# A change to a kernel

A Trainium2 kernel in raw Bass. Each change is traced through the code before it is run; then its result is given, and at the end why.

## The inputs

From the reference program:

~~~python
D_MODEL = 1024
BATCH = 1
SEQ = 1024
DEPTH = 2
DEC_BATCH = 8
DEC_SEQ = 4
PAST_LEN = 8192
PAGE_SIZE = 128
MIX_W = D_MODEL
N_MIXERS = 4
BRANCH_W = MIX_W // N_MIXERS
S5_CH = 16
S5_GROUPS = BRANCH_W // S5_CH
S5_STATE = 64
HGRN_HEADS = 4
HGRN_DK = 64
HGRN_DV = BRANCH_W // HGRN_HEADS
MLSTM_HEADS = 4
MLSTM_DH = BRANCH_W // MLSTM_HEADS
RET_HEADS = 4
RET_DK = 32
RET_DV = BRANCH_W // RET_HEADS
ROPE_BASE = 10000.0
CHUNK = 64
EPS = 1e-6
LOGI_PAD = -1e30
PROJ_SIZES = (
    BRANCH_W, BRANCH_W,
    HGRN_HEADS * HGRN_DK, HGRN_HEADS * HGRN_DK, BRANCH_W, BRANCH_W,
    BRANCH_W, BRANCH_W, BRANCH_W, BRANCH_W, MLSTM_HEADS, MLSTM_HEADS, BRANCH_W,
    RET_HEADS * RET_DK, RET_HEADS * RET_DK, BRANCH_W, BRANCH_W,
)
D_IN = sum(PROJ_SIZES)
kernel_name = 'hymba_style_s5_hgrn2_mlstm_retnet_step'
~~~

The reference program's inputs, by name, type and shape:

~~~text
x_prompt: float32 [1, 1024, 1024]
x_sample: float32 [8, 4, 1024]
state_s5_re: float32 [2, 8, 16, 64]
state_s5_im: float32 [2, 8, 16, 64]
state_hgrn: float32 [2, 8, 4, 64, 64]
state_mlstm_C: float32 [2, 8, 4, 64, 64]
state_mlstm_n: float32 [2, 8, 4, 64]
state_mlstm_m: float32 [2, 8, 4]
state_ret: float32 [2, 8, 4, 32, 64]
norm_w: float32 [2, 1024]
w_in: float32 [2, 1024, 3592]
w_out: float32 [2, 1024, 1024]
final_norm_w: float32 [1024]
s5_lambda_re: float32 [2, 16, 64]
s5_lambda_im: float32 [2, 16, 64]
s5_B_re: float32 [2, 16, 64, 16]
s5_B_im: float32 [2, 16, 64, 16]
s5_C_re: float32 [2, 16, 16, 64]
s5_C_im: float32 [2, 16, 16, 64]
s5_D: float32 [2, 256]
s5_log_dt: float32 [2, 16]
s5_w_glu: float32 [2, 256, 256]
hgrn_lb_logits: float32 [2, 256]
mlstm_b_i: float32 [2, 4]
mlstm_b_f: float32 [2, 4]
~~~

## The kernel

This version passes the check below. Parts that the changes do not touch are left out, as marked.

~~~python
from contextlib import ExitStack
import numpy as np
import concourse.bass as bass
from concourse import mybir
F32 = mybir.dt.float32
F32R = mybir.dt.float32r
U8 = mybir.dt.uint8
ALU = mybir.AluOpType
ACT = mybir.ActivationFunctionType
AX = mybir.AxisListType.X
P = 128
D = 1024
KT = D // P
SEQ, DEPTH, NB, DSEQ = 1024, 2, 8, 4
PAST = 8192
HALF = SEQ // 2
TS = NB * DSEQ
W = HALF + TS
WP = HALF + P
CH = 128
NCH = HALF // CH
WC = 264
# ... lines 23 to 33 left out
BLOCK = {b[0]: b for b in BLOCKS}
# ... lines 35 to 39 left out
    def inc(self, key):
        assert key in self.value and key not in self.fired, (self.name, key)
        self.fired.add(key)
        return self.sem, self.unit
    def at(self, key):
        return self.sem, self.value[key]
class Chain:
    def __init__(self, nc, ctx, name):
        self.sem, self.n = ctx.enter_context(nc.semaphore(name)), 0
    def inc(self):
        self.n += 1
        return self.sem, 1
    def now(self):
        return self.sem, self.n
class Bank:
    def __init__(self, nc, ctx, name, uses, tensor):
        self.t = tensor
        self.full = Signal(nc, ctx, name + "_full", uses)
        self.free = Signal(nc, ctx, name + "_free", uses)
    def claim(self, pe, key):
        i = self.full.keys.index(key)
        if i:
            pe.wait_ge(*self.free.at(self.full.keys[i - 1]))
def pieces_of_block(n, name):
    odd = n % 2
    kinds = ([(j, m) for j in range(2) for m in range(1 + odd)] if BLOCK[name][3] == "ch"
             else [(t,) for t in range(NCH + odd)])
    return [(n, name) + k for k in kinds]
def weave(a, b):
# ... lines 69 to 75 stand in the diff
        return out
    a, b = groups(a), groups(b)
    out, i, j = [], 0, 0
    while i < len(a) or j < len(b):
        if j >= len(b) or (i < len(a) and i * len(b) <= j * len(a)):
            out += a[i]
            i += 1
        else:
            out += b[j]
            j += 1
    return out
def long_piece(k):
    return BLOCK[k[1]][3] == "ch" and k[0] % 2 == 0
def make_plan(parts):
    passes = range(2 * DEPTH)
    def project(n, br, after=None):
# ... lines 92 to 102 left out
    def mix(n, br):
        if br not in parts:
            return []
        cs, out = range(NCH + n % 2), []
        if br == "hg":
            out += [((br, n, 0), x) for x in ("A0", "AX", "A1")]
            for c in cs:
                more = c + 1 in cs
                out += [((br, n, c), "B0")]
                out += [((br, n, c + 1), "A0")] * more
                out += [((br, n, c), "P")]
                out += [((br, n, c + 1), "AX")] * more
                out += [((br, n, c), "Q")]
                out += [((br, n, c - 1), "D")] * (c > 0)
                out += [((br, n, c), "I")] * (c == NCH)
                out += [((br, n, c), "C")]
                out += [((br, n, c + 1), "A1")] * more
                out += [((br, n, c), "N")]
                out += [((br, n, c), "S")] * (c == NCH)
            out += [((br, n, cs[-1]), "D")]
            return out
        for c in cs:
            out.append(((br, n, c), "B0"))
            if c:
                out.append(((br, n, c - 1), "D"))
            out += [((br, n, c), "I")] * (c == NCH)
            out += [((br, n, c), "C"), ((br, n, c), "N")]
            out += [((br, n, c), "S")] * (c == NCH)
        return out + [((br, n, cs[-1]), "D")]
    def norm(n):
        return [(("norm", n), t) for t in range(NCH + n % 2)]
    def outs(n):
        return [(("out", n), (n, b, t)) for b in range(4) for t in range(NCH + n % 2)]
    def s5set(l):
        return [(("s5set", l), x) for x in ("e", "v", "w", "s")] if "s5" in parts else []
    def s5(n, stages):
        return [(("s5", n), x) for x in stages] if "s5" in parts else []
# ... lines 140 to 144 left out
    plan = first + weave(project(0, "hg", {"hg_f": [(("hgpre", 0), None)]}), s5set(0)[:2]) + head[:k] + s5set(0)[2:]
    head = head[k:]
    filler = []
    for n in passes:
# ... lines 149 to 151 left out
        half = project(n, "s5", {"s5_x": s5(n, "u")})
        if n + 1 in passes:
            plan += weave(mix(n, "rt"), half + norm(n + 1))
            plan += weave(s5(n, "wysgz"), project(n + 1, "hg", {"hg_f": [(("hgpre", n + 1), None)]}))
# ... lines 156 to 168 stand in the diff
DLEV = [16, 8, 4, 2, 1]
DB = 32
CONST = {}
def constants():
# ... lines 173 to 192 left out
    at, cols = 0, []
    for k, a in parts.items():
        a = np.asarray(a, np.float32)
        full = np.zeros((P, a.shape[1]), np.float32)
# ... lines 197 to 209 left out
    for half in range(2):
# ... lines 211 to 218 left out
def trunk_kernel(nc, inp, out, parts=("hg", "ml", "rt", "s5")):
    plan = make_plan(parts)
    ctx = ExitStack()
    with ctx:
        def sb(name, shape, dt=F32):
            return ctx.enter_context(nc.sbuf_tensor(name, shape, dt))
        def signal(name, keys, unit=1):
            return Signal(nc, ctx, name, keys, unit)
        def tiles_of(n):
            return range(NCH + n % 2)
        def chunk_len(c):
            return CH if c < NCH else TS
        def cols(c):
            return slice(c * CH, c * CH + chunk_len(c))
        def outs_of(n):
            return [(n, b, t) for b in range(4) for t in tiles_of(n)]
        steps = list(dict.fromkeys(s for s, _ in plan))
        norm_tiles = [(s[1], t) for s in steps if s[0] == "norm" for t in tiles_of(s[1])]
        final_tiles = [("final", t) for t in range(2 * NCH + 1)]
        all_tiles = norm_tiles + final_tiles
        tslot = {k: i % 2 for i, k in enumerate(all_tiles)}
# ... lines 240 to 242 left out
        w_loads, proj_uses = [], []
        for s, part in plan:
            if s[0] == "norm":
                proj_uses += [("norm", s[1], part, g) for g in range(2)]
            elif s[0] == "proj" and part[0] == "mm":
                if part[1] == pieces_of_block(*s[1:])[0]:
                    w_loads.append(s[1:])
                proj_uses.append(part[1])
            elif s[0] == "out":
# ... lines 252 to 257 stand in the diff
        oslot = {k: i % 3 for i, k in enumerate(out_pieces)}
        last_piece = {b: [k for k in pieces if k[:2] == b][-1] for b in in_blocks}
        mixes = [s for s in steps if s[0] in ("hg", "ml", "rt")]
# ... lines 261 to 263 left out
        def mix_rows(br, n):
            if br == "hg" and n % 2:
                return [8, 9]
            return {"s5": [0, 1], "hg": [2, 3], "ml": [4, 5], "rt": [6, 7]}[br]
        def mix_order(n):
# ... lines 269 to 275 stand in the diff
                score_keys += [s + (i,) for i in range(4)]
            elif s[0] == "s5" and part == "w":
                score_keys.append(s + (0,))
                upd_keys += [s + ("w",)] * odd
# ... lines 280 to 303 left out
        psum = ctx.enter_context(nc.psum_tensor("psum", [P, 8, 512], F32))
        PB = [Bank(nc, ctx, f"proj{i}", [k for k in proj_uses if bank_of[k] == i], psum[:, i, :]) for i in range(3)]
        scores = Bank(nc, ctx, "scores", score_keys, psum[:, 3:5, :])
        outb = Bank(nc, ctx, "outb", mixes, psum[:, 5, :])
        aux = Bank(nc, ctx, "aux", aux_keys, psum[:, 6, :])
        upd = Bank(nc, ctx, "upd", upd_keys, psum[:, 7, :])
        const = sb("const", [P, inp["c_packed"].shape[1]])
        cm = sb("cm", [P, inp["c_masks"].shape[1]], U8)
        def C(name):
# ... lines 313 to 327 stand in the diff
        mv = sb("mv", [P, 4, 2])
        rs = sb("rs", [P, 4])
        ST = sb("ST", [P, 4, CH])
        STs = sb("STs", [TS, 4, TS])
# ... lines 332 to 341 left out
        hq2 = sb("hq2", [P, 2, 2 * W])
        D32 = sb("D32", [P, 4, DB])
# ... lines 344 to 348 left out
        class Carve:
            def __init__(self, name, size):
                self.t, self.at, self.size, self.name = sb(name, [P, size]), 0, size, name
            def take(self, *shape, rows=P):
# ... lines 353 to 362 left out
        R1.at = 0
        hq, hk, hcum = R1.take(2 * W), R1.take(2 * W), R1.take(2 * W)
        hv, hgate = R1.take(5, 256), R1.take(5, 256)
        at = R1.at
        E = R1.take(10, 2 * CH)
        R1.at = at
        hf, hu = R1.take(2 * W), R1.take(2 * W)
        R1.at = 0
        rq, rk = R1.take(4, W), R1.take(W)
        rv, rgate = R1.take(5, 256), R1.take(5, 256)
        at = R1.at
        rtab, rtmp = R1.take(4, W), R1.take(2, HALF)
        R1.at = at
        xt, normw = R1.take(2, D), R1.take(D)
# ... lines 377 to 380 left out
        G_, SP_, M_, WK_, A_ = range(5)
        R2.at = 0
# ... lines 383 to 385 left out
        at = R2.at
        ct = [R2.take(8 * 9 * 16) for _ in range(2)]
        R2.at = at
        cWT = R2.take(8, 2, P)
        cK = cW.rearrange("p r q s c -> p (r q s c)")[0:16, :].rearrange("p (g x) -> p g x", g=16)
        R2.at = 0
        ux, U = R2.take(2, W), R2.take(16, 72)
        sG = R2.take(2, 8, 64)
        at = R2.at
        sX, sE = R2.take(2, 8, 65), R2.take(2, 8, 64)
        R2.at = at
        yT = R2.take(2, W)
        R2.at = at + 8 * 65 * 2 + 1024
        sMx = R2.take(16 * P)
        sWT, sT = sMx.rearrange("p (q r x) -> p q r x", q=8, r=2), sMx.rearrange("p (g x) -> p g x", g=16)
        at = R2.at
        sV = R2.take(2, 8, P)
        R2.at = at
        stmp = [R2.take(8, 64) for _ in range(2)]
        R2.at = at
        yg = R2.take(2, W)
        R2.at = at + 2048
# ... lines 408 to 416 left out
        s5c = sb("s5c", [P, DEPTH, 3, 8])
        s5v = sb("s5v", [P, 26, 16])
        s5i = sb("s5i", [P, 16], mybir.dt.int32)
        s5x = sb("s5x", [P, 2, 8])
# ... lines 421 to 427 left out
        yd = nc.dram_tensor("yd", (256, W), F32, kind="Internal").ap()
        vexp = [QE.rearrange("p l a t -> p (l a t)")[0:TS, 768 + 512 * i:1280 + 512 * i] for i in range(2)]
# ... lines 430 to 435 stand in the diff
            if n >= 2:
                return x_rows(x1, n, t)
            return x_rows(inp["x_prompt"][0], n, t) if t < NCH else inp["x_sample"].rearrange("b s d -> (b s) d")
        const_in = signal("const_in", ["packed"], 16)
        small_in = signal("small_in", ["masks", "b_i", "b_f"], 16)
        row_in = signal("row_in", ["re", "im", "dt", "lb", "D"], 16)
# ... lines 442 to 453 stand in the diff
        th_keys = [k for k in pieces if BLOCK[k[1]][4] == "av"]
        th_done = signal("th_done", th_keys)
        xo_in = [signal(f"xo_in{s}", [k for k in out_pieces if oslot[k] == s], 16) for s in range(3)]
        xo_sum = signal("xo_sum", out_pieces)
        xo_out = [signal(f"xo_out{s}", [k for k in out_pieces if oslot[k] == s], 16) for s in range(3)]
        rot_done = signal("rot_done", range(2 * DEPTH))
        ml_clear = signal("ml_clear", range(2 * DEPTH))
        tab_in = signal("tab_in", range(2 * DEPTH), 16)
        pool_done = Chain(nc, ctx, "pool_done")
        act_done = Chain(nc, ctx, "act_done")
        dve_done = Chain(nc, ctx, "dve_done")
# ... lines 465 to 489 left out
        m_out = signal("m_out", [(l, i) for l in range(DEPTH) for i in range(2)], 16)
        ss_in = signal("ss_in", [m + (i,) for m in samples for i in range(ss_parts[m[0]])], 16)
        ss_new = signal("ss_new", samples)
        ss_out = signal("ss_out", [m + (i,) for m in samples for i in range(ss_parts[m[0]])], 16)
        last_prompt = [m for m in mixes if m[1] % 2 and m[2] == NCH - 1]
        ps_parts = {"hg": 4, "ml": 8, "rt": 1}
        ps_out = signal("ps_out", [m + (i,) for m in last_prompt for i in range(ps_parts[m[0]])], 16)
# ... lines 497 to 505 left out
        s5_in = {i: signal(f"s5_in_{i}", s5n, 16) for i in ("E", "W", "G", "T", "V", "Y")}
# ... lines 507 to 516 left out
        s5_dve = signal("s5_dve", [s + (i,) for s in s5n for i in ("skip", "cube", "gelu", "mixed")])
        s5_out = signal("s5_out", [s + (i, b) for s in s5n if s[1] % 2 for i in range(2) for b in "dp"], 16)
# ... lines 519 to 524 left out
        def before(keys, key, back=1):
            i = keys.index(key)
            return keys[i - back] if i >= back else None
# ... lines 528 to 542 left out
        def by_chunk(buf, j, at, ln, rows=slice(0, P)):
# ... lines 544 to 551 left out
        def weight_columns(k):
# ... lines 553 to 556 left out
            return inp["w_in"][l][:, c0:c0 + width], width
        @block.sync
        def _(sp):
# ... lines 560 to 566 stand in the diff
                if prev is not None:
                    if prev in final_tiles:
# ... lines 569 to 579 stand in the diff
            sp.dma_start(dt_pairs, inp["s5_log_dt"].rearrange("l (q a) -> (l q) a", a=2)).then_inc(*row_in.inc("dt"))
            sp.dma_start(param_rows[0:16, 0, :], inp["s5_lambda_re"].rearrange("l (q a) p -> (l q) (a p)", a=2)).then_inc(*row_in.inc("re"))
            sp.dma_start(param_rows[0:16, 1, :], inp["s5_lambda_im"].rearrange("l (q a) p -> (l q) (a p)", a=2)).then_inc(*row_in.inc("im"))
            sp.dma_start(param_rows[0:4, 3, :], inp["hgrn_lb_logits"].rearrange("l (j p) -> (l j) p", p=P)).then_inc(*row_in.inc("lb"))
            sp.dma_start(param_rows[0:4, 4, :], inp["s5_D"].rearrange("l (j p) -> (l j) p", p=P)).then_inc(*row_in.inc("D"))
            sp.dma_start(const[:, :], inp["c_packed"]).then_inc(*const_in.inc("packed"))
            load_x((0, 0))
            sp.dma_start(cm_wide, inp["c_masks"]).then_inc(*small_in.inc("masks"))
            sp.dma_start(gb[:, 0:2], inp["mlstm_b_i"].rearrange("l h -> h l")).then_inc(*small_in.inc("b_i"))
            sp.dma_start(gb[:, 2:4], inp["mlstm_b_f"].rearrange("l h -> h l")).then_inc(*small_in.inc("b_f"))
            norm_weights(0)
            load_x((0, 1))
            for k in w_loads[:2]:
                src, width = weight_columns(k)
# ... lines 594 to 597 left out
            for s, part in plan:
# ... lines 599 to 694 left out
                elif s[0] == "proj" and part == ("mm", pieces_of_block(*s[1:])[0]):
                    n = s[1]
                    if s[2] == "ml_ifg" and n % 2:
                        if n // 2:
                            sp.wait_ge(*pre_dve.at(("mlpre", n - 2, 0)))
                        sp.dma_start(m0[:, :], inp["state_mlstm_m"][n // 2].rearrange("b h -> h b")).then_inc(*m_in.inc(n // 2))
                    if s[2] == "rt_qk":
                        m = [m for m in hg_mixes if m[1] == n]
                        if m:
                            sp.wait_ge(*y_done.at(m[-1]))
# ... lines 705 to 710 stand in the diff
                    sp.dma_start(out["d_mlstm_m"][l].rearrange("b h -> h b"),
                                 rows[:, M_, HALF + DSEQ - 1:W:DSEQ]).then_inc(*m_out.inc((l, 0)))
                    sp.dma_start(out["p_mlstm_m"][l].rearrange("b h -> h b"), rows[:, M_, HALF - 1:HALF]).then_inc(*m_out.inc((l, 1)))
                elif s in samples and part in ("B0", "D"):
                    l = s[1] // 2
                    i = samples.index(s)
                    if i and part == "B0":
                        prev = samples[i - 1]
                        sp.wait_ge(*ss_out.at(prev + (ss_parts[prev[0]] - 1,)))
# ... lines 720 to 753 left out
                elif s[0] == "out":
# ... lines 755 to 758 left out
                    if prev is not None:
                        sp.wait_ge(*xo_out[slot].at(prev))
                    c = slice(k[1] * 256, (k[1] + 1) * 256)
                    sp.dma_start(xo[0:chunk_len(k[2]), slot, :], x_src(n, k[2])[:, c]).then_inc(*xo_in[slot].inc(k))
                    for kk in ([ks[i - 2]] if i >= 2 else []) + (ks[-2:] if i == len(ks) - 1 else []):
                        sp.wait_ge(*xo_sum.at(kk))
# ... lines 765 to 790 stand in the diff
            blocks = list(in_blocks)
            def split_low():
                b = blocks.pop(0)
                prev = before(in_blocks, b, 2)
                if prev is not None:
                    pool.wait_ge(*PB[bank_of[last_piece[prev]]].full.at(last_piece[prev]))
                pool.wait_ge(*whi_done.at(b))
                width = BLOCK[b[1]][2]
                for g in range(4):
                    ks = slice(2 * g, 2 * g + 2)
                    nc.gpsimd.tensor_tensor(wlo[:, hslot[b], ks, 0:width], wraw[:, wslot[b], ks, 0:width],
                                            whi[:, hslot[b], ks, 0:width].bitcast(F32), ALU.subtract).then_inc(*wlo_done.inc(b + (g,)))
# ... lines 803 to 808 stand in the diff
            for s, part in plan:
                if s[0] == "norm":
                    if part == 0:
# ... lines 812 to 819 left out
                    nc.gpsimd.tensor_scalar(rs[0:T, :], mv[0:T, :, 1], EPS if s[0] == "rt" else 4 * EPS, 4.0,
                                            ALU.add, ALU.mult).then_inc(*pool_done.inc())
# ... lines 822 to 826 left out
        def _(act):
            act.wait_ge(*pool_setup.at("all"))
            blocks = list(in_blocks)
            def split_high():
# ... lines 831 to 836 left out
                nc.scalar.activation(whi[:, hslot[b], :, 0:width], wraw[:, wslot[b], :, 0:width], ACT.Copy).then_inc(*whi_done.inc(b))
            loads = list(w_loads[2:])
            def load_until(i):
                while loads and len(w_loads) - len(loads) <= i:
                    k = loads.pop(0)
                    prev = before(w_loads, k, 2)
                    if prev[1] == "wo":
                        act.wait_ge(*PB[bank_of[(prev[0], prev[2], tiles_of(prev[0])[-1])]].full.at((prev[0], prev[2], tiles_of(prev[0])[-1])))
                    else:
                        act.wait_ge(*whi_done.at(prev))
                        act.wait_ge(*wlo_done.at(prev + (3,)))
# ... lines 848 to 858 stand in the diff
                                     accum_out=ssq[0:r, tslot[k]:tslot[k] + 1]).then_inc(*ssq_done.inc(k))
            act.wait_ge(*row_in.at("D"))
            nc.scalar.activation(param_rows[0:16, 2, :].rearrange("p (a x) -> p a x", a=2), dt_pairs.rearrange("p (a o) -> p a o", o=1).broadcast_to([16, 2, 64]),
# ... lines 862 to 864 left out
            nc.scalar.activation(s5v[:, 0:3, :], aux.t[:, 0:48].rearrange("p (k x) -> p k x", k=3), ACT.Copy).then_inc(*params.inc("s5"))
            nc.scalar.activation(s5d[:, :, :], aux.t[:, 52:56].rearrange("p (l j) -> p l j", l=DEPTH), ACT.Copy).then_inc(*params.inc("D"))
            act.wait_ge(*params.at("D"))
# ... lines 868 to 872 left out
            def take_piece(k):
                n, name = k[:2]
                bank = PB[bank_of[k]]
# ... lines 876 to 917 left out
                elif name == "s5_x":
                    hi = min(at + ln, HALF)
                    parts_ = [(at, hi, 8, 0)] + [(HALF, W, DSEQ, HALF)] * (at + ln > HALF)
                    for a, e, tau, base in parts_:
                        size = HALF if base == 0 else TS
                        dst = ux[:, k[2], base:base + size].rearrange("p (t b) -> p t b", t=tau)[:, :, (a - base) // tau:(e - base) // tau]
# ... lines 924 to 927 left out
            for s, part in plan:
                if s[0] == "norm":
# ... lines 930 to 939 left out
                    for g in range(2):
                        u = ("norm", n, t, g)
                        act.wait_ge(*PB[bank_of[u]].full.at(u))
# ... lines 943 to 945 left out
                if s[0] == "proj" and part == ("mm", pieces_of_block(*s[1:])[0]):
                    load_until(w_loads.index(s[1:]) + 1)
                if split_after(s, part):
# ... lines 949 to 954 stand in the diff
                    take_piece(part[1])
                elif s[0] == "s5set" and part == "p2":
# ... lines 957 to 961 left out
                    act.wait_ge(*act_done.now())
                    nc.scalar.activation(cs, ph, ACT.Sin, scale=-0.5, bias=C("halfpi")).then_inc(*vec_act.inc("sin"))
                elif s[0] == "s5set" and part == "e":
                    l = s[1]
                    act.wait_ge(*aux.full.at(s + ("C",)))
                    for ri in range(2):
                        for f in range(2):
                            for a in range(2):
                                src = aux.t[64 * a:64 * a + 64, (2 * ri + f) * P:(2 * ri + f + 1) * P].rearrange("p (q a c) -> p q a c", q=4, a=2)[:, :, a, :]
# ... lines 971 to 973 left out
                elif s[0] == "s5set" and part == "w":
# ... lines 975 to 979 left out
                    for r in range(2):
                        act.wait_ge(*scores.full.at(s + (2 + r,)))
                        for a in range(2):
                            dst = cK.rearrange("p (q a) x -> p q a x", a=2)[:, 4 * r:4 * r + 4, a, :]
# ... lines 984 to 1133 left out
                elif s in mixes and part == "D":
                    br, n, c = s
                    T = chunk_len(c)
                    mk_ = s + ("mixed",)
                    act.wait_ge(*aux.full.at(mk_))
# ... lines 1139 to 1144 stand in the diff
            keep_phase = []
            def settle():
                dve.wait_ge(*dve_done.now())
# ... lines 1148 to 1152 left out
            nc.vector.tensor_tensor(lb[:, 4:6], lb[:, 0:2], mx, ALU.subtract).then_inc(*dve_done.inc())
            nc.vector.tensor_tensor(lb[:, 6:8], lb[:, 2:4], mx, ALU.subtract).then_inc(*lb_done.inc("diff"))
# ... lines 1155 to 1161 left out
            nc.vector.tensor_copy(cm[:, :], cm_wide).then_inc(*dve_done.inc())
            nc.vector.tensor_tensor(lb[:, 0:2], lb[:, 6:8], mx, ALU.mult).then_inc(*dve_done.inc())
            nc.vector.tensor_tensor(lb[:, 2:4], lb[:, 4:6], mx, ALU.mult).then_inc(*lb_done.inc("all"))
# ... lines 1165 to 1172 stand in the diff
                n, name = k[:2]
                bank = PB[bank_of[k]]
                ps, at, ln = piece_psum(k)
# ... lines 1176 to 1178 left out
                if kind == "av":
# ... lines 1180 to 1188 left out
                    if name == "s5_g":
                        v, dst = th[:, i, 0:ln], mixT[:, k[2], at:at + ln]
                    else:
                        v, dst = th[0:ln, i, 0:256], gate_of[name[:2]][0:ln, at, :]
# ... lines 1193 to 1217 left out
            for s, part in plan:
# ... lines 1219 to 1253 left out
                    def tt(o, a, b, op):
                        nc.vector.tensor_tensor(o, a, b, op).then_inc(*dve_done.inc())
# ... lines 1256 to 1407 left out
                elif s[0] == "s5" and part == "u":
# ... lines 1409 to 1412 left out
                    k = last_piece[(n, "s5_x")]
                    dve.wait_ge(*PB[bank_of[k]].full.at(k))
                    mls = [m for m in mixes if m[0] == "ml" and m[1] == n]
# ... lines 1416 to 1422 stand in the diff
                        nc.vector.tensor_tensor(o, a, b, op).then_inc(*(inc or dve_done.inc()))
                    if not odd:
                        if n:
                            dve.wait_ge(*s5_out.at(("s5", n - 1, 1, "p")))
                        nc.vector.memset(s5x[:, :, :], 0.0).then_inc(*dve_done.inc())
# ... lines 1428 to 1451 stand in the diff
                    settle()
                    tt(sX[:, 0, :, 1:65], t, u, ALU.add)
# ... lines 1454 to 1459 left out
                    nc.vector.tensor_copy(s5x[:, :, :], sX[:, :, :, 64]).then_inc(*dve_done.inc())
# ... lines 1461 to 1704 left out
                elif s in mixes and part == "N":
# ... lines 1706 to 1737 left out
                    else:
                        src = outb.t[0:T, 0:256].rearrange("p (h v) -> p h v", h=4)
# ... lines 1740 to 1766 left out
                    nc.vector.tensor_tensor(yf, yf, rs[0:T, :].rearrange("p (h o) -> p h o", o=1).broadcast_to([T, 4, 64]), ALU.mult).then_inc(*y_done.inc(s))
                elif s[0] == "out":
                    k = part
                    r, sl = chunk_len(k[2]), oslot[k]
# ... lines 1771 to 1779 stand in the diff
        @block.tensor
        def _(pe):
            pe.wait_ge(*const_in.at("packed"))
# ... lines 1783 to 1787 left out
            for s, part in plan:
                if s[0] == "norm":
                    for t in [part]:
                        r = chunk_len(t)
                        pe.wait_ge(*h_done.at((s[1], t)))
                        for g in range(2):
                            u = ("norm", s[1], t, g)
                            bank = PB[bank_of[u]]
# ... lines 1796 to 1800 left out
                elif s[0] == "proj" and part[0] in ("mm", "mm2"):
                    b, n = s[1:], s[1]
                    pe.wait_ge(*whi_done.at(b))
                    sl = hslot[b]
                    for k in [part[1]]:
                        bank = PB[bank_of[k]]
# ... lines 1807 to 2025 left out
                            mm = nc.tensor.matmul(scores.t[p0:p0 + dk, 0 if br == "rt" else h // 2, :], kT[0:T, h * dk:(h + 1) * dk], vexp[h % 2],
                                                  start=True, stop=True)
# ... lines 2028 to 2047 left out
                        mm = nc.tensor.matmul(o, stt[0:T, h, 0:T], v(h), start=br == "ml", stop=True)
# ... lines 2049 to 2077 left out
                elif s in mixes and part == "D":
                    br, n, c = s
                    T = chunk_len(c)
                    pe.wait_ge(*y_done.at(s))
                    xk = s + ("mixed",)
                    aux.claim(pe, xk)
# ... lines 2084 to 2089 stand in the diff
                        if s5n:
                            pe.wait_ge(*s5_dve.at(("s5", n, "mixed")))
                        done = [k for k in aux_keys if k[0] not in ("s5set", "params") and k[1] <= n]
                        if done:
                            pe.wait_ge(*aux.free.at(done[-1]))
                    b = (n, "wo", k[1])
                    if k[2] == 0:
                        pe.wait_ge(*wr_in[wslot[b]].at(b))
                    bank = PB[bank_of[k]]
# ... lines 2099 to 2104 stand in the diff
OUTPUTS = {
    "y_prompt": (1, SEQ, D), "y_sample": (NB, DSEQ, D),
    "p_s5_re": (DEPTH, 1, 16, 64), "p_s5_im": (DEPTH, 1, 16, 64), "p_hgrn": (DEPTH, 1, 4, 64, 64),
# ... lines 2108 to 2113 left out
def kernel(**inputs):
# ... lines 2115 to 2120 left out
    inp = {k: nc.dram_tensor("in_" + k, a.shape, mybir.dt.from_np(a.dtype), kind="ExternalInput").ap() for k, a in arrays.items()}
# ... lines 2122 to 2125 left out
~~~

## The check

Each version is built for the chip and then run in the instruction-level simulator with its race detector on. The run must end, and the outputs must be finite and agree with the reference within bounds. A version can fail by a data race, a semaphore race, a deadlock, NaN or inf, wrong values, a read of memory that it has not written, or a refusal by the build. The simulator fills memory that was never written with NaN and refuses most reads of bytes that still belong to an earlier tile.

## Change 1, to the kernel above

~~~diff
--- before.py
+++ after.py
@@ -69,7 +69,7 @@
     def groups(steps):
         out = []
         for x in steps:
-            if out and (x[1] in ("A0", "AX", "A1", "P", "Q", "N", "u", "store") or x[1] is None or isinstance(x[1], tuple) and x[1][0] == "take"):
+            if out and (x[0][0] == "final" or x[1] in ("A0", "AX", "A1", "P", "Q", "N", "u", "store") or x[1] is None or isinstance(x[1], tuple) and x[1][0] == "take"):
                 out[-1].append(x)
             else:
                 out.append([x])
@@ -156,13 +156,20 @@
             head = mix(n + 1, "hg")
             filler = weave(outs(n), s5set(1)) if n == 0 else outs(n)
         else:
-            last, o = [(("final",), t) for t in range(2 * NCH + 1)], outs(n)
-            k = 3 * (NCH + 1)
-            tail = o[k:k + 2]
+            done = [(("final",), t) for t in range(2 * NCH + 1)]
+            a = [(("last",), (0,) + k) for k in LAST_ORDER]
+            m = mix(n, "rt")
+            k = m.index((("rt", n, NCH), "I")) if m else 0
+            early = []
+            for i in range(6):
+                early += done[i:i + 1] * (i < NCH) + a[i:i + 1]
+            plan += weave(m[:k], half + early)
+            plan += s5(n, "w") + a[6:9] + s5(n, ["w2"]) + a[9:12] + s5(n, ["w3"]) + a[12:15] + m[k:k + 1] + s5(n, "ys") + m[k + 1:] + a[15:17]
+            plan += s5(n, "g") + a[17:18] + s5(n, "z") + a[18:]
             for t in range(NCH + 1):
-                tail += o[k + 2 + t:k + 3 + t] + last[NCH + t:NCH + t + 1]
-            plan += weave(mix(n, "rt"), half + s5(n, "wys")) + s5(n, "gz") + weave(o[:k], last[:NCH]) + tail
+                plan += [(("last",), (1, b, t)) for b in range(4)] + done[NCH + t:NCH + t + 1]
     return plan
+LAST_ORDER = [(b, t) for b in (0, 1) for t in range(3)] + [(b, t) for b in (0, 1) for t in (3, 4)] + [(b, t) for b in (2, 3) for t in range(NCH + 1)]
 LEVELS = [64, 32, 16, 8, 4, 2, 1]
 NL = len(LEVELS)
 SLEV = [2, 1]
@@ -252,6 +259,10 @@
                 if part[2] == 0:
                     w_loads.append((s[1], "wo", part[1]))
                 proj_uses.append(part)
+            elif s[0] == "last":
+                if part[0] == 0 and part[1] < 2 and part[2] == 0:
+                    w_loads.append((2 * DEPTH - 1, "wo", part[1]))
+                proj_uses.append(s + part)
         bank_of = {k: i % 3 for i, k in enumerate(proj_uses)}
         wslot = {k: i % 2 for i, k in enumerate(w_loads)}
         hslot = {k: i % 2 for i, k in enumerate(in_blocks)}
@@ -269,7 +280,7 @@
             return [k for br in ("s5", "hg", "ml", "rt") for k in mix_rows(br, n)]
         score_keys, upd_keys, aux_keys = [], [], [("params", -1)]
         for s, part in plan:
-            odd = s[0] != "final" and s[1] % 2
+            odd = s[0] not in ("final", "last") and s[1] % 2
             if s[0] == "s5set" and part == "e":
                 aux_keys.append(s + ("C",))
             elif s[0] == "s5set" and part == "w":
@@ -313,15 +324,20 @@
             at, rows, width = CONST[name]
             return const[0:rows, at:at + width]
         ident = C("ident")
+        with nc.sbuf_tensor("tail_x", [P, 2 * D], F32) as tail_x:
+            pass
         hhi = sb("hhi", [P, KT, W], F32R)
         hlo = sb("hlo", [P, KT, W], F32R)
         wraw = sb("wraw", [P, 2, KT, WC])
+        with nc.sbuf_tensor("tail_w", [P, 2, KT, WC], F32) as tail_w:
+            pass
         whi = sb("whi", [P, 2, KT, WC], F32R)
         wlo = sb("wlo", [P, 2, KT, WC], F32R)
         mixT = sb("mixT", [P, 10, W])
         xo = sb("xo", [P, 3, 256])
         th = sb("th", [P, 2, 512])
         ssq = sb("ssq", [P, 2])
+        ssq_rest = sb("ssq_rest", [P, 2])
         rstd = sb("rstd", [P, 2])
         epow = sb("epow", [P, 4])
         stats = sb("stats", [P, 4, 6])
@@ -430,6 +446,17 @@
         gate_of = {"hg": hgate, "rt": rgate, "ml": mgate}
         x1 = nc.dram_tensor("x1", (SEQ + TS, D), F32, kind="Internal").ap()
         x2 = nc.dram_tensor("x2", (SEQ + TS, D), F32, kind="Internal").ap()
+        LAST = 2 * DEPTH - 1
+        tail_rows = {NCH - 1 + i: tail_x[:, i * D:(i + 1) * D].rearrange("p (a x) -> p a x", a=2) for i in range(2)}
+        for i in range(2):
+            tail_rows[i] = hq2.rearrange("p a x -> p (a x)")[:, i * D:(i + 1) * D].rearrange("p (a x) -> p a x", a=2)
+        tail_rows[2] = mixT[:, 2:4, 0:HALF]
+        def tail_block(t, b):
+            return tail_rows[t][0:chunk_len(t), b // 2, b % 2 * 256:b % 2 * 256 + 256]
+        def tail_weights(b):
+            if b < 2:
+                return wraw[:, wslot[(LAST, "wo", b)], :, 0:256]
+            return tail_w[:, hslot[(LAST, ("s5_x", "s5_g")[b - 2])], :, 0:256]
         def x_rows(x, n, t):
             return x[n % 2 * HALF + t * P:n % 2 * HALF + (t + 1) * P, :] if t < NCH else x[SEQ:SEQ + TS, :]
         def x_src(n, t):
@@ -442,12 +469,16 @@
         dt_rows = signal("dt_rows", ["wide"])
         params = signal("params", ["lb", "s5", "D"])
         nw_in = signal("nw_in", [s[1] for s in steps if s[0] == "norm"] + ["final"], 16)
-        xt_in = [signal(f"xt_in{s}", [k for k in all_tiles if tslot[k] == s], 16) for s in range(2)]
+        xt_in = [signal(f"xt_in{s}", [k for k in norm_tiles + final_tiles[:NCH] if tslot[k] == s], 16) for s in range(2)]
         ssq_done = signal("ssq_done", all_tiles)
         rstd_done = signal("rstd_done", all_tiles)
-        h_done = signal("h_done", all_tiles)
+        h_done = signal("h_done", norm_tiles + final_tiles[:NCH])
+        tail_in = signal("tail_in", range(NCH + 1), 16)
+        tail_w_in = signal("tail_w_in", (2, 3), 16)
+        tail_done = signal("tail_done", [(t, a) for t in range(NCH + 1) for a in range(2)])
+        tail_out = signal("tail_out", [(t, a) for t in range(NCH + 1) for a in range(2)], 16)
         hhi_done = signal("hhi_done", [k + (g,) for k in norm_tiles for g in range(2)])
-        y_out = [signal(f"y_out{s}", [k for k in final_tiles if tslot[k] == s], 16) for s in range(2)]
+        y_out = [signal(f"y_out{s}", [k for k in final_tiles[:NCH] if tslot[k] == s], 16) for s in range(2)]
         wr_in = [signal(f"wr_in{s}", [k for k in w_loads if wslot[k] == s], 16) for s in range(2)]
         whi_done = signal("whi_done", in_blocks)
         wlo_done = signal("wlo_done", [b + (g,) for b in in_blocks for g in range(4)])
@@ -560,7 +591,7 @@
             def load_x(k):
                 n, t = k
                 if k in final_tiles:
-                    src = x_rows(x2, 1, NCH) if t == 2 * NCH else x_rows(x2, t // NCH, t % NCH)
+                    src = x_rows(x2, 0, t)
                 else:
                     src = x_src(n, t)
                 prev = before(all_tiles, k, 2)
@@ -569,11 +600,13 @@
                         sp.wait_ge(*y_out[tslot[prev]].at(prev))
                     else:
                         sp.wait_ge(*PB[bank_of[("norm",) + prev + (1,)]].full.at(("norm",) + prev + (1,)))
-                sp.dma_start(xt[0:P if t != (NCH if n != "final" else 2 * NCH) else TS, tslot[k], :], src).then_inc(*xt_in[tslot[k]].inc(k))
+                sp.dma_start(xt[0:chunk_len(t), tslot[k], :], src).then_inc(*xt_in[tslot[k]].inc(k))
             def stored(n):
                 for s in range(3):
                     ks = [k for k in out_pieces if k[0] <= n and oslot[k] == s]
                     sp.wait_ge(*xo_out[s].at(ks[-1]))
+            def tail_load(t):
+                sp.dma_start(tail_rows[t][0:chunk_len(t)], x_src(LAST, t).rearrange("p (a x) -> p a x", a=2)).then_inc(*tail_in.inc(t))
             def norm_weights(n):
                 src = inp["final_norm_w"] if n == "final" else inp["norm_w"][n // 2]
                 sp.dma_start(normw[:, :], src.rearrange("(o d) -> o d", o=1).broadcast_to([P, D])).then_inc(*nw_in.inc(n))
@@ -705,6 +738,11 @@
                         else:
                             sp.wait_ge(*PB[bank_of[("norm", n, tiles_of(n)[-1], 1)]].full.at(("norm", n, tiles_of(n)[-1], 1)))
                         sp.dma_start(rtab, inp["c_rot"][n % 2].rearrange("p (k w) -> p k w", k=4)).then_inc(*tab_in.inc(n))
+                        if n == LAST:
+                            k = outs_of(n - 1)[-1]
+                            sp.wait_ge(*PB[bank_of[k]].full.at(k))
+                            for t in range(NCH - 1):
+                                tail_load(t)
                 elif s[0] == "mlpre" and part == "store" and s[1] % 2:
                     l = s[1] // 2
                     sp.wait_ge(*pre_dve.at(s + (0,)))
@@ -765,26 +803,34 @@
                         sp.dma_start(x_rows(x1 if n < 2 else x2, n, kk[2])[:, kk[1] * 256:(kk[1] + 1) * 256],
                                      xo[0:chunk_len(kk[2]), oslot[kk], :]).then_inc(*xo_out[oslot[kk]].inc(kk))
                 elif s[0] == "final":
-                    k = ("final", part)
                     if part == 0:
-                        stored(2 * DEPTH - 2)
+                        sp.wait_ge(*rot_done.at(LAST))
+                        stored(LAST - 1)
                         norm_weights("final")
-                    for b in range(4) if part >= NCH else ():
-                        kk = (2 * DEPTH - 1, b, part - NCH)
-                        sp.wait_ge(*xo_out[oslot[kk]].at(kk))
-                    load_x(k)
-                    for t in ([part - 1] if part else []) + ([part] if part == 2 * NCH else []):
+                    if part < NCH:
+                        load_x(("final", part))
+                    for t in ([part - 1] if 0 < part < NCH else []) + ([part] if part == NCH - 1 else []):
                         kk = ("final", t)
                         sp.wait_ge(*h_done.at(kk))
-                        dst = (out["y_sample"].rearrange("b s d -> (b s) d") if t == 2 * NCH
-                               else out["y_prompt"][0, t * P:(t + 1) * P, :])
-                        sp.dma_start(dst, xt[0:TS if t == 2 * NCH else P, tslot[kk], :]).then_inc(*y_out[tslot[kk]].inc(kk))
-            for sgl in [*y_out, ss_out, ps_out, m_out, s5_out]:
+                        sp.dma_start(out["y_prompt"][0, t * P:(t + 1) * P, :], xt[:, tslot[kk], :]).then_inc(*y_out[tslot[kk]].inc(kk))
+                    for a in range(2) if part >= NCH else ():
+                        t = part - NCH
+                        dst = out["y_prompt"][0, part * P:(part + 1) * P, :] if t < NCH else out["y_sample"].rearrange("b s d -> (b s) d")
+                        sp.wait_ge(*tail_done.at((t, a)))
+                        sp.dma_start(dst[:, a * HALF:(a + 1) * HALF], tail_rows[t][0:chunk_len(t), a, :]).then_inc(*tail_out.inc((t, a)))
+                elif s[0] == "last" and part == (0,) + LAST_ORDER[0]:
+                    k = last_piece[(LAST, "s5_g")]
+                    sp.wait_ge(*PB[bank_of[k]].full.at(k))
+                    tail_load(NCH - 1)
+                    tail_load(NCH)
+                    for b in (2, 3):
+                        sp.dma_start(tail_weights(b), inp["w_out"][LAST // 2][:, b * 256:(b + 1) * 256].rearrange("(k p) c -> p k c", p=P)).then_inc(*tail_w_in.inc(b))
+            for sgl in [*y_out, tail_out, ss_out, ps_out, m_out, s5_out]:
                 if sgl.fired:
                     sp.wait_ge(*sgl.at(sgl.keys[-1]))
         @block.gpsimd
         def _(pool):
-            for v, x in ((epow[:, :], -0.5), (ST[:, :, :], 0.0), (STs[:, :, :], 0.0), (ssq[:, :], 0.0), (mixT[:, :, :], 0.0), (hq2[:, :, :], 0.0), (D32[:, :, :], 0.0)):
+            for v, x in ((epow[:, :], -0.5), (ST[:, :, :], 0.0), (STs[:, :, :], 0.0), (ssq[:, :], 0.0), (ssq_rest[:, :], 0.0), (mixT[:, :, :], 0.0), (hq2[:, :, :], 0.0), (D32[:, :, :], 0.0)):
                 nc.gpsimd.memset(v, x).then_inc(*pool_done.inc())
             pool.wait_ge(*pool_done.now())
             nc.gpsimd.memset(small[:, :], 0.0).then_inc(*pool_setup.inc("all"))
@@ -803,6 +849,9 @@
             def power(k):
                 s = tslot[k]
                 pool.wait_ge(*ssq_done.at(k))
+                if k in final_tiles[NCH:]:
+                    nc.gpsimd.tensor_tensor(ssq[:, s:s + 1], ssq[:, s:s + 1], ssq_rest[:, s:s + 1], ALU.add).then_inc(*pool_done.inc())
+                    pool.wait_ge(*pool_done.now())
                 nc.gpsimd.tensor_scalar(rstd[:, s:s + 1], ssq[:, s:s + 1], 1.0 / D, EPS, ALU.mult, ALU.add).then_inc(*pool_done.inc())
                 pool.wait_ge(*pool_done.now())
                 nc.gpsimd.tensor_tensor(rstd[:, s:s + 1], rstd[:, s:s + 1], epow[:, 0:1], ALU.pow).then_inc(*rstd_done.inc(k))
@@ -848,11 +897,23 @@
                     src, width = weight_columns(k)
                     nc.scalar.dma_start(wraw[:, wslot[k], :, 0:width], src.rearrange("(k p) c -> p k c", p=P)).then_inc(*wr_in[wslot[k]].inc(k))
             def square_sum(k):
-                act.wait_ge(*xt_in[tslot[k]].at(k))
+                tail = k in final_tiles[NCH:]
                 prev = before(all_tiles, k, 2)
                 if prev is not None:
                     act.wait_ge(*rstd_done.at(prev))
-                r = P if k[1] != (NCH if k[0] != "final" else 2 * NCH) else TS
+                if tail:
+                    t, sl = k[1] - NCH, tslot[k]
+                    r = chunk_len(t)
+                    act.wait_ge(*ssq_done.at(before(all_tiles, k)))
+                    for a in range(2):
+                        for b in (2 * a, 2 * a + 1):
+                            u = ("last", 1, b, t)
+                            act.wait_ge(*PB[bank_of[u]].free.at(u))
+                        nc.scalar.activation(th[0:r, a, :], tail_rows[t][0:r, a, :], ACT.Square,
+                                             accum_out=(ssq_rest if a else ssq)[0:r, sl:sl + 1]).then_inc(*(ssq_done.inc(k) if a else act_done.inc()))
+                    return
+                act.wait_ge(*xt_in[tslot[k]].at(k))
+                r = chunk_len(k[1])
                 if before(all_tiles, k):
                     act.wait_ge(*ssq_done.at(before(all_tiles, k)))
                 nc.scalar.activation(th[0:r, :, :].rearrange("p a b -> p (a b)"), xt[0:r, tslot[k], :], ACT.Square,
@@ -949,6 +1010,8 @@
                     split_high()
                 if s[0] == "proj" and part == ("mm", pieces_of_block(*s[1:])[0]):
                     load_until(w_loads.index(s[1:]) + 2)
+                if s[0] == "last" and part[0] == 0 and part[1] < 2 and part[2] == 0:
+                    load_until(w_loads.index((LAST, "wo", part[1])) + 1)
                 if s[0] == "out" and part[2] == 0:
                     load_until(w_loads.index((s[1], "wo", part[1])) + 1)
                 if s[0] == "proj" and part[0] == "take":
@@ -1139,6 +1202,9 @@
                     nc.scalar.activation(mixT[:, mix_rows(br, n)[0]:mix_rows(br, n)[1] + 1, cols(c)],
                                          aux.t[:, 0:256].rearrange("p (j t) -> p j t", j=2)[:, :, 0:T], ACT.Copy).then_inc(*aux.free.inc(mk_))
                 elif s[0] == "final":
+                    if part == 0:
+                        for k in th_keys[-2:]:
+                            act.wait_ge(*PB[bank_of[k]].free.at(k))
                     square_sum(("final", part))
         @block.vector
         def _(dve):
@@ -1165,8 +1231,15 @@
             dve.wait_ge(*lb_done.at("all"))
             def scale_rows(k):
                 sl = tslot[k]
-                r = P if k[1] != (NCH if k[0] != "final" else 2 * NCH) else TS
                 dve.wait_ge(*rstd_done.at(k))
+                if k in final_tiles[NCH:]:
+                    t = k[1] - NCH
+                    r = chunk_len(t)
+                    for a in range(2):
+                        v = tail_rows[t][0:r, a, :]
+                        nc.vector.scalar_tensor_tensor(v, v, rstd[0:r, sl:sl + 1], normw[0:r, a * HALF:(a + 1) * HALF], ALU.mult, ALU.mult).then_inc(*tail_done.inc((t, a)))
+                    return
+                r = chunk_len(k[1])
                 nc.vector.scalar_tensor_tensor(xt[0:r, sl, :], xt[0:r, sl, :], rstd[0:r, sl:sl + 1], normw[0:r, :],
                                                ALU.mult, ALU.mult).then_inc(*h_done.inc(k))
             def take_piece(k):
@@ -1416,7 +1489,7 @@
                     if mls:
                         dve.wait_ge(*aux.full.at(mls[-1] + ("mixed",)))
                     nc.vector.memset(U[64:128, :, 64:72], 0.0).then_inc(*s5_clear.inc(s))
-                elif s[0] == "s5" and part == "w":
+                elif s[0] == "s5" and part in ("w", "w2", "w3"):
                     n, l = s[1], s[1] // 2
                     odd = n % 2
                     def tt(o, a, b, op, inc=None):
@@ -1428,24 +1501,30 @@
                     wr, wi = (scores.t[:, i, :].rearrange("p (q b) -> p q b", q=8) for i in range(2))
                     Er, Ei = sE[:, 0], sE[:, 1]
                     t, u = stmp
-                    dve.wait_ge(*s5_in["E"].at(s))
-                    dve.wait_ge(*scores.full.at(s + (0,)))
-                    tt(t, Er, wr, ALU.mult)
-                    tt(u, Ei, wi, ALU.mult)
-                    settle()
-                    tt(sG[:, 0], t, u, ALU.subtract)
-                    settle()
-                    tt(t, Er, wi, ALU.mult)
-                    tt(u, Ei, wr, ALU.mult, scores.free.inc(s + (0,)))
-                    settle()
-                    dve.wait_ge(*scores.free.at(s + (0,)))
-                    tt(sG[:, 1], t, u, ALU.add)
-                    settle()
-                    for i in range(2):
-                        for q in range(8):
-                            nc.vector.tensor_tensor_scan(sG[:, i, q, :], s5c[:, l, 2, q:q + 1].broadcast_to([P, 64]), sG[:, i, q, :],
-                                                         s5x[:, i, q:q + 1], ALU.mult, ALU.add).then_inc(*dve_done.inc())
-                    nc.vector.tensor_copy(sX[:, :, :, 0], s5x[:, :, :]).then_inc(*dve_done.inc())
+                    if part == "w":
+                        dve.wait_ge(*s5_in["E"].at(s))
+                        dve.wait_ge(*scores.full.at(s + (0,)))
+                        tt(t, Er, wr, ALU.mult)
+                        tt(u, Ei, wi, ALU.mult)
+                        settle()
+                        tt(sG[:, 0], t, u, ALU.subtract)
+                        settle()
+                        tt(t, Er, wi, ALU.mult)
+                        tt(u, Ei, wr, ALU.mult, scores.free.inc(s + (0,)))
+                        settle()
+                        dve.wait_ge(*scores.free.at(s + (0,)))
+                        tt(sG[:, 1], t, u, ALU.add)
+                        if n == LAST:
+                            continue
+                    if part != "w3":
+                        settle()
+                        for i in range(2):
+                            for q in range(8):
+                                nc.vector.tensor_tensor_scan(sG[:, i, q, :], s5c[:, l, 2, q:q + 1].broadcast_to([P, 64]), sG[:, i, q, :],
+                                                             s5x[:, i, q:q + 1], ALU.mult, ALU.add).then_inc(*dve_done.inc())
+                        nc.vector.tensor_copy(sX[:, :, :, 0], s5x[:, :, :]).then_inc(*dve_done.inc())
+                        if n == LAST:
+                            continue
                     settle()
                     tt(t, Er, sG[:, 0], ALU.mult)
                     tt(u, Ei, sG[:, 1], ALU.mult)
@@ -1771,9 +1850,26 @@
                     bank = PB[bank_of[k]]
                     dve.wait_ge(*xo_in[sl].at(k))
                     dve.wait_ge(*bank.full.at(k))
-                    nc.vector.tensor_tensor(xo[0:r, sl, :], xo[0:r, sl, :], bank.t[0:r, 0:256], ALU.add).then_inc(*bank.free.inc(k))
+                    for g in range(4 if r == TS else 1):
+                        w = 64 if r == TS else 256
+                        v = xo[0:r, sl, g * w:(g + 1) * w]
+                        nc.vector.tensor_tensor(v, v, bank.t[g * r:g * r + r, 0:w], ALU.add).then_inc(*(bank.free.inc(k) if g == 3 or r != TS else dve_done.inc()))
                     dve.wait_ge(*bank.free.at(k))
                     nc.vector.memset(small[0:1, 58:59], 0.0).then_inc(*xo_sum.inc(k))
+                elif s[0] == "last":
+                    h, b, t = part
+                    r = chunk_len(t)
+                    bank = PB[bank_of[s + part]]
+                    dve.wait_ge(*bank.full.at(s + part))
+                    if h:
+                        u = s + (0, b, t)
+                        dve.wait_ge(*PB[bank_of[u]].free.at(u))
+                    else:
+                        dve.wait_ge(*tail_in.at(t))
+                    for g in range(4 if t == NCH else 1):
+                        w = 64 if t == NCH else 256
+                        v = tail_block(t, b)[:, g * w:(g + 1) * w]
+                        nc.vector.tensor_tensor(v, v, bank.t[g * r:g * r + r, 0:w], ALU.add).then_inc(*(bank.free.inc(s + part) if g == 3 or t < NCH else dve_done.inc()))
                 elif s[0] == "final":
                     dve.wait_ge(*nw_in.at("final"))
                     scale_rows(("final", part))
@@ -2084,6 +2180,25 @@
                     for j in range(2):
                         mm = nc.tensor.transpose(aux.t[:, j * P:j * P + T], y[0:T, 2 * j:2 * j + 2, :], ident[0:T, 0:T])
                     mm.then_inc(*aux.full.inc(xk))
+                elif s[0] == "last":
+                    h, b, t = part
+                    if part == (0,) + LAST_ORDER[0]:
+                        pe.wait_ge(*aux.free.at([k for k in aux_keys if k[0] == "ml" and k[-1] == "mixed"][-1]))
+                    if part == (1, 0, 0):
+                        pe.wait_ge(*s5_dve.at(("s5", LAST, "mixed")))
+                        pe.wait_ge(*aux.free.at([k for k in aux_keys if k[0] == "rt" and k[-1] == "mixed"][-1]))
+                    if h == 0:
+                        pe.wait_ge(*(wr_in[wslot[(LAST, "wo", b)]].at((LAST, "wo", b)) if b < 2 else tail_w_in.at(b)))
+                    bank = PB[bank_of[s + part]]
+                    bank.claim(pe, s + part)
+                    r, wo = chunk_len(t), tail_weights(b)
+                    kts = (6, 7, 0, 1) if h else (2, 3, 4, 5)
+                    for kt in kts:
+                        x = mixT[:, mix_order(LAST)[kt], cols(t)]
+                        for g in range(4 if t == NCH else 1):
+                            w = 64 if t == NCH else 256
+                            mm = nc.tensor.matmul(bank.t[r * g:r * g + r, 0:w], x, wo[:, kt, g * w:(g + 1) * w], start=kt == kts[0], stop=kt == kts[-1])
+                    mm.then_inc(*bank.full.inc(s + part))
                 elif s[0] == "out":
                     n, k = s[1], part
                     if k == outs_of(n)[0]:
@@ -2099,6 +2214,11 @@
                     bank.claim(pe, k)
                     r = chunk_len(k[2])
                     for kt, row in enumerate(mix_order(n)):
+                        if r == TS:
+                            for g in range(4):
+                                mm = nc.tensor.matmul(bank.t[TS * g:TS * g + TS, 0:64], mixT[:, row, k[2] * P:k[2] * P + r], wraw[:, wslot[b], kt, 64 * g:64 * g + 64],
+                                                      start=kt == 0, stop=kt == 7)
+                            continue
                         mm = nc.tensor.matmul(bank.t[0:r, 0:256], mixT[:, row, k[2] * P:k[2] * P + r], wraw[:, wslot[b], kt, 0:256],
                                               start=kt == 0, stop=kt == 7)
                     mm.then_inc(*bank.full.inc(k))
~~~

### Trace

1. The hunks in order:
 - `groups` glues "final" steps to the previous group.
 - `make_plan` replaces the last pass's outs with "last" steps (h, b, t), `LAST_ORDER`, and s5 parts "w", "w2", "w3".
 - `w_loads`/`proj_uses` get the two "wo" blocks and 40 "last" uses over 3 PSUM banks.
 - `odd` skips "last".
 - `tail_x` and `tail_w` alias later SBUF tensors; `ssq_rest` is new.
 - `tail_rows`, `tail_block` and `tail_weights` name the views.
 - New signals are `tail_in`, `tail_w_in`, `tail_done`, `tail_out`; `xt_in`, `h_done`, `y_out` shrink to `final_tiles[:NCH]`.
 - SP: `load_x`, `tail_load`, loads at rt_qk, final stores, and loads at the first "last".
 - Pool: memset of `ssq_rest`, and an add in `power`.
 - ACT: `square_sum` tail branch, `load_until`, th waits.
 - DVE: `scale_rows` tail, split "w", four-part sample adds, "last" adds.
 - PE: "last" matmuls, sample matmuls in four column tiles.

2. Plan order. `LAST_ORDER` is 6 + 4 + 10 = 20 entries. The slices 0:6, 6:9, 9:12, 12:15, 15:17, 17:18 and 18: cover all 20. The h=1 entries are 5 tiles of 4. The done entries are 0..3 early and 4..8 at the end. Every key fires once.

3. Space and aliases. `tail_x` is 2*1024*4 = 8192 bytes, inside `hhi` (8*544*4 = 17408). `tail_w` is 2*8*264*4 = 16896 bytes, the size of `whi`. Is `hhi` dead when rows 3 and 4 load? SP waits for the last s5_g piece on its full signal, and PE matmuls complete in order, so the projections of pass 3 have been read. The same wait covers `whi`.

4. `hq2` holds 2*1088 = 2176 floats, and rows 0 and 1 need 2048. SP reaches the load after `y_done` of the last hg mix, and after the last out piece of pass 2 is full. Row 2 sits in `mixT` rows 2 and 3; `mix_rows("hg", 3)` is [8, 9], so pass 3 does not use rows 2 and 3, and pass 2's outs have read them. The position of outs(2) relative to rt_qk is in lines left out, so whether SP could wait on itself there cannot be settled.

5. PE "last". With h=0, kts (2,3,4,5) map to mixT rows 8, 9, 4, 5, which are hg and ml. With h=1, (6,7,0,1) map to rt and s5. The ml wait precedes the first; the s5 and rt waits precede (1, 0, 0). For t=4, r=32 and g=0..3 give output partitions 0, 32, 64, 96 with 64 columns. Each start clears bits in its own quadrant only, which the Trainium skill's PSUM page states for groups in different quadrants. The last matmul's increment covers the rest, since matmuls complete in program order.

6. DVE sample adds: SBUF input and output at partition 0, PSUM input at 32g, 32 partitions. Only one input is in SBUF, so no quadrant pair of SBUF inputs arises. The four slices are disjoint columns. h=1 waits for the h=0 bank free before rewriting the block.

7. "w" split. For n=3 part "w" ends after the add into `sG[:, 1]`, "w2" begins with `settle()`, scans and copies, and "w3" settles again before reading `sG`. For n<3 part "w" runs all of it as before. `s5x` for odd passes is what the even pass's printed `tensor_copy` from `sX[:, :, :, 64]` wrote.

8. Norm tail. ACT squares halves a=0 into `ssq` and a=1 into `ssq_rest`. Pool waits `ssq_done`, which the second increments on an in-order queue. Each waits for `free` on the last adds of its own half. The `th` waits at final 0 cover the last two th pieces.

9. Semaphore values of `tail_in`. It is `signal("tail_in", range(NCH + 1), 16)`, one semaphore with unit 16: at(0)=16, at(1)=32, at(2)=48, at(3)=64, at(4)=80. SP executes `for t in range(NCH - 1): tail_load(t)`, three DMAs back to back with no wait between them. DVE waits `tail_in.at(t)`; at the first "last" step t=0, the value is 16. Can other increments meet it? Each DMA posts its 16 as separate per-engine increments, and tiles 1 and 2 are in flight with tile 0. Eight from tile 0 and eight from tile 1 also make 16. The Trainium skill's DMA page says exactly this: with two DMAs in flight on one semaphore, a wait for the earlier can pass before it has landed, and issuing on one queue does not order completion.

10. Does anything close it? Before its wait on 16, DVE has no wait on `tail_in` for 48, and SP itself never waits on `tail_in`. The full signals DVE consumes come from PE, which does not wait on `tail_in` either. The long time between issue and use is no ordering. Loads 3 and 4 are also issued together, and the wait for t=3 is 64.

11. `tail_w_in` has keys (2, 3) and one semaphore. SP issues both DMAs in a row; PE waits `tail_w_in.at(2)` = 16 before (0, 2, 0). Block 3's 16 increments go to the same semaphore. The same shape appears again. The printed signals waited on mid-stream are instead split by slot (`xt_in`, `xo_in`, `wr_in`) or by name (`s5_in`), and grouped ones such as `row_in` are waited at their last key, "D".

12. Forecast. The aliases, PSUM tiles and split scans hold on the printed lines. The unresolved item is the placement of outs(2). The firmest fault is the intermediate wait on a semaphore shared by several in-flight DMAs, on `tail_in` and again on `tail_w_in`. Unless some other wait orders the loads before it, it exists on every schedule as an ambiguous wait, so a semaphore race report is expected first, ahead of any stale data.

Verdict before the run: it fails with a semaphore race (chance of passing: 13 in 100).

### Result

The version passed the check.

## Why change 1 passed

A near version failed with a data race:

~~~text
RaceCondition: Single-core race (core 0)
WRITE(th) without proper synchronization with prior op READ(th) which is DVE instruction #2376, but this WRITE is only synchronized with DVE instructions through #2375.
Prior Instruction I-7725 : DVE TensorScalarPtr wait:S[th_done]>=77 out=[dt.float32@mixT_set+544:[[5440, 128], [1, 256]]] in=[dt.float32@th_set:[[1024, 128], [1, 256]], 1, dt.float32@psum_set+1024:[[4096, 128], [1, 256]]] op0=AluOpType.add reverse0=False op1=AluOpType.mult reverse1=False apply_transpose=False is_tensor_scalar_addr=False is_scalar_tensor_tensor=True is_tensor_tensor_scan=False negate_second_output=False  update:S[proj2_free]++1
[cut]
~~~

From that version to this one:

~~~diff
--- before.py
+++ after.py
@@ -1203,4 +1203,7 @@
                                          aux.t[:, 0:256].rearrange("p (j t) -> p j t", j=2)[:, :, 0:T], ACT.Copy).then_inc(*aux.free.inc(mk_))
                 elif s[0] == "final":
+                    if part == 0:
+                        for k in th_keys[-2:]:
+                            act.wait_ge(*PB[bank_of[k]].free.at(k))
                     square_sum(("final", part))
         @block.vector
~~~

The change moves `final` tiles 0 to 3 forward, into `half + early`, directly behind the projection whose last `av` pieces use `th`. On ACT `square_sum` writes `th`. On DVE `take_piece` for `s5_g` reads `v = th[:, i, 0:ln]` and, by the message, its read increments a bank's free semaphore. The other waits printed in `square_sum` for tile 0 (`xt_in`, `rstd_done`, `ssq_done`) do not follow from that read.

The near version lacked only the added lines. Its report pairs a WRITE of `th` with DVE #2376, I-7725, which reads `th_set` and PSUM, writes `mixT_set+544` for 256 columns and updates `proj2_free`. The offset 544 is `mixT` row 1, so the piece is from the second half of `s5_g`. The write was ordered only through #2375. That the writer is the first `final` square is likely, since the WRITE's instruction is not printed, but the edit sits directly before it.

`for k in th_keys[-2:]` waits on `.free.at(k)` for both last pieces at `part == 0`. The in-order DVE queue covers earlier reads, and the in-order ACT queue covers later squares. The rule is the checker's: a write must be synchronized with another engine's prior read of the same bytes.

In the old plan `s5(n, "gz")` stood before the `final` tiles. So did the last rt `D`, where ACT waits on `aux.full`, which PE signals only after DVE's `y_done`, and that comes behind the `s5_g` reads.

The trace in hindsight. Step 9, carried into step 12, went wrong. It takes `tail_in.at(t)` with three loads in flight and concludes that a semaphore race report comes first. The counting is right, and the Trainium skill's DMA page does call such a wait unsafe on trn2. Likewise `load_x(("final", 1))` is issued after loads 3 and 4 and both `tail_w_in` loads, and its `xt_in` reaches DVE through `rstd_done`, and PE through the banks' `free` signals, before their waits on 64 and 16, so this checker had nothing to object to. These printed lines remove that hazard (a chip was not run).

Step 12 says that, unless some other wait orders the loads before it, the ambiguous wait exists "on every schedule"; with these orderings it exists on none.

The place that mattered got one clause in step 8, "The `th` waits at final 0 cover the last two th pieces", with no reader, writer or increment traced. The printed `v, dst = th[:, i, 0:ln], mixT[...]` against `nc.scalar.activation(th[0:r, :, :]...` showed why a wait that follows from those reads is needed.

To carry over. When a plan change moves a step that overwrites shared scratch to an earlier place, find the scratch's last reader on another engine and a wait that follows from that reader's completion. Before forecasting a DMA semaphore hazard, look for a wait that already covers the loads, such as one on the full count of a later DMA of the same queue that uses all the same engines.
